# A change to a kernel

A Trainium2 kernel in raw Bass. Each change is traced through the code before it is run; then its result is given, and at the end why.

## The inputs

From the reference program:

~~~python
D_MODEL = 1024
BATCH = 1
SEQ = 512
DEPTH = 1
D_MIX = D_MODEL
ATTN_WIDTH = D_MIX // 2
HEAD_DIM = 64
N_HEADS = ATTN_WIDTH // HEAD_DIM
CONV_WIDTH = D_MIX - ATTN_WIDTH
CONV_GROUPS = CONV_WIDTH // HEAD_DIM
CONV_K = 31
D_IN = 3 * ATTN_WIDTH + N_HEADS + 2 * CONV_WIDTH
D_FF = int(math.ceil((8 * D_MODEL / 3) / 256) * 256)
Q_BLOCK = 128
N_MOD = 6
EPS = 1e-6
DEPTH_2 = 2
N_A_LAYERS = DEPTH_2 // 2
N_B_LAYERS = DEPTH_2 - N_A_LAYERS
M_EXPAND = 2
M_D_INNER = M_EXPAND * D_MODEL
M_HEADDIM = 64
M_HEADS = M_D_INNER // M_HEADDIM
M_GROUPS = 4
M_D_STATE = 128
M_D_CONV = 4
M_CHUNK = 128
M_CONV_DIM = M_D_INNER + 2 * M_GROUPS * M_D_STATE
M_IN_DIM = 2 * M_D_INNER + 2 * M_GROUPS * M_D_STATE + M_HEADS
SB_HEAD_DIM = 64
SB_HEADS = D_MODEL // SB_HEAD_DIM
SB_WIDTH = SB_HEADS * SB_HEAD_DIM
SB_BLOCK = 128
_drawn_inputs = setup_inputs
def setup_inputs(seed=0):
    out = dict(first_inputs(seed))
    for name, value in second_inputs(seed + 1).items():
        if name != "x":
            out[name + "_2"] = value
    return out
def setup_inputs(seed=0):
    import zlib
    import numpy as np
    out = dict(_drawn_inputs(seed))
    spreads = {}
    factors = {'conv_b': 8.0,
     'conv_ln_g': 3.706,
     'conv_ln_b': 8.0,
     'mix_pre_g': 2.847,
     'mix_post_g': 3.576,
     'ffn_pre_g': 2.721,
     'ffn_post_g': 4.053,
     'ada_b': 3.491,
     'ada_b_2': 4.789,
     'norm_g_2': 2.669,
     'm_conv_b_2': 8.0,
     'm_d_2': 11.914,
     'm_norm_g_2': 4.145,
     'kv_ada_b_2': 8.0,
     'kv_norm_g_2': 8.0}
    for name, (base, spread) in spreads.items():
        noise = np.random.default_rng([zlib.crc32(name.encode()), seed]).standard_normal(out[name].shape)
        drawn = base * np.exp(spread * noise) if base else spread * noise
        out[name] = __import__('jax').numpy.asarray(drawn.astype(out[name].dtype))
    for name, factor in factors.items():
        out[name] = (out[name] * factor).astype(out[name].dtype)
    return out
~~~

## The kernel

This version passes the check below. Parts that the changes do not touch are left out, as marked.

~~~python
from contextlib import ExitStack
import numpy as np
import concourse.bass as bass
from concourse import mybir
F32 = mybir.dt.float32
F32R = mybir.dt.float32r
ALU = mybir.AluOpType
ACT = mybir.ActivationFunctionType
AX = mybir.AxisListType
P = 128
S = 512
TB = S // P
D = 1024
KT = D // P
# ... lines 15 to 34 left out
FIRST = {}
# ... lines 36 to 56 left out
def at(c, i):
    return c + 2 * i
# ... lines 59 to 69 left out
def build(nc, x_in, panels, ada, vecs, cst, w_f, w_dt, x_kept, ac_rows, out):
    ctx = ExitStack()
    with ctx:
        def sem(name):
            return ctx.enter_context(nc.semaphore(name))
# ... lines 75 to 85 left out
        wlo = sbuf(ctx, "wlo", [P, 2, 16, P], F32R)
# ... lines 87 to 96 left out
        ps = ctx.enter_context(nc.psum_tensor("ps", [P, 8, S], F32))
# ... lines 98 to 109 left out
        hi_split = sem("hi_split")
        lo_split = sem("lo_split")
        panels_used = sem("panels_used")
        pair_free = [sem("pair_free0"), sem("pair_free1")]
# ... lines 114 to 128 left out
        def load_panel(e, c, i):
            if c + (0 if isinstance(i, int) else 0) >= 2 or not isinstance(i, int):
                e.wait_ge(lo_split, at(c - 1, i))
            e.dma_start(raw[:, c % 2, :, :].rearrange("p t n -> p (t n)"),
                        panels[at(c, i)]).then_inc(w_landed[c % 2], 16)
        def load_ada(e, c, i):
            if c >= ADA_POOL + 2 or not isinstance(i, int):
                e.wait_ge(acc_ready, at(c - 1, i))
            e.dma_start(ada_raw[:, c % 2, :, :].rearrange("p k n -> p (k n)"),
                        ada[at(c, i)]).then_inc(ada_landed[c % 2], 16)
        def split_hi(e, c, i):
            e.wait_ge(w_landed[c % 2], (c // 2 + i + 1) * 16)
            if c >= 2 or not isinstance(i, int):
                e.wait_ge(panels_used, at(c - 1, i))
            e.activation(whi[:, c % 2, :, :], raw[:, c % 2, :, :], ACT.Copy).then_inc(hi_split, 1)
        def split_lo(e, c, i):
            e.wait_ge(hi_split, at(c + 1, i))
            e.tensor_tensor(wlo[:, c % 2, :, :], raw[:, c % 2, :, :], whi[:, c % 2, :, :].bitcast(F32),
                            ALU.subtract).then_inc(lo_split, 1)
        def ada_reduce(e, c, i, sums=None):
# ... lines 149 to 153 left out
            for width, before, done in ((4, ada_mul, ada_add), (2, ada_add, ada_add2), (1, ada_add2, acc_ready)):
                e.wait_ge(before, at(c + 1 - ADA_POOL, i))
                if width == 1 and sums is None:
                    e.wait_ge(mod_done, at(c - 1, i))
                part = ada_raw[:, c % 2, 0:width, :]
                e.tensor_tensor((ada_acc[:, c % 2, :] if sums is None else sums).unsqueeze(1) if width == 1 else part, part,
                                ada_raw[:, c % 2, width:2 * width, :], ALU.add).then_inc(done, 1)
        def ada_columns(e, c, i):
            e.wait_ge(acc_ready, at(c + 1, i))
# ... lines 163 to 167 left out
        def ada_rows(pe, n, c, src, bank, col=0, apart=2):
# ... lines 169 to 171 left out
            for half in range(2):
                for g in range(TB):
                    k = 2 * g + half
                    mm = pe.matmul(ps[32 * g:32 * g + 32, bank, col:col + 256], cs[:, which, k:k + 1].to_broadcast([P, 32]),
                                   src[:, k, :], start=half == 0, stop=half == 1, skip_group_check=True)
            mm.then_inc(rows_done, 1)
        def ada_keep(act, n, bank, col=0):
# ... lines 179 to 182 left out
        def ada_turn(pe, n, c, bank=MODB):
# ... lines 184 to 186 left out
                               start=True, stop=True)
            mm.then_inc(mod_done, 1)
        def read_mod(e, a0, a1, bank=MODB):
            e.wait_ge(mod_done, a1)
            lo, hi = 2 * a0, 2 * a1
# ... lines 192 to 210 stand in the diff
            def step(i, u):
                if load:
                    load_panel(e, c0 + u + 4, i)
                if hi:
                    split_hi(e, c0 + u + 2, i)
                if lo:
                    split_lo(e, c0 + u + 2, i)
# ... lines 218 to 224 left out
        nsem = {k: sem(k) for k in ("bank_done", "kept", "sq_ready", "ss_used", "std_ready", "rs_ready", "spread", "scaled",
                                    "x_new0", "x_new1", "ss_late", "y_scaled", "r_kept", "out_pool", "h0_ready", "hi_ready", "lo_ready", "coef_ready", "out_ready",
                                    "out_stored")}
        done = {k: 0 for k in nsem}
        warm = sbuf(ctx, "warm", [P, 8])
        rsq = sbuf(ctx, "rsq", [P, P])
        ORDER = [7, 6, 0, 1, 2, 3, 4, 5]
        SUMS_AFTER = {3: (0, 1, 2), 5: (3, 4), 7: (5, 6)}
        SPARE = {1: 0, 3: 1, 5: 3, 7: 5}
        def counting(**used):
            base = dict(done)
            for name, n in used.items():
                done[name] += n
            return lambda name, count: (nsem[name], base[name] + count)
        def token_sums(pe, no, s, j, sq, bank):
            pe.wait_ge(*no("sq_ready", s * KT + j + 1))
            for b in range(TB):
                mm = pe.matmul(ps[32 * b:32 * b + 32, bank, 0:P], ones[:, 0:32],
                               sq[:, (s * KT + j) % sq.shape[1], b * P:(b + 1) * P], start=j == 0, stop=j == KT - 1,
                               skip_group_check=True)
            mm.then_inc(nsem["ss_used"], 1)
        HALF = (slice(0, S // 2), slice(S // 2, S))
        ROWS = (slice(0, P // 2), slice(P // 2, P))
        def half_sums(pe, a, bank, src, first, final):
            for i in range(2):
                b = 2 * a + i
                mm = pe.matmul(ps[32 * b:32 * b + 32, bank, 0:P], ones[:, 0:32], src[:, i * P:(i + 1) * P], start=first,
                               stop=final, skip_group_check=True)
            return mm
        def half_std(act, a, bank):
            act.activation(rsq[ROWS[a], :], ps[ROWS[a], bank, 0:P], ACT.Sqrt, bias=eps[ROWS[a], 0:1],
                           scale=1.0 / D).then_inc(nsem["std_ready"], 1)
        def half_rs(dve, no, a):
            dve.wait_ge(*no("std_ready", a + 1))
            dve.reciprocal(rsq[ROWS[a], :], rsq[ROWS[a], :]).then_inc(nsem["rs_ready"], 1)
        def half_spread(pe, no, a, bank):
# ... lines 261 to 264 left out
            mm.then_inc(nsem["spread"], 1)
        def token_std(act, no, s, bank):
            act.wait_ge(*no("ss_used", (s + 1) * KT))
            act.activation(rsq[:], ps[:, bank, 0:P], ACT.Sqrt, bias=eps[:, 0:1],
                           scale=1.0 / D).then_inc(nsem["std_ready"], 1)
        def token_rs(dve, no, s):
            dve.wait_ge(*no("std_ready", s + 1))
            dve.reciprocal(rsq[:], rsq[:]).then_inc(nsem["rs_ready"], 1)
        def spread(pe, no, s, bank):
# ... lines 274 to 277 left out
            mm.then_inc(nsem["spread"], 1)
        def post_norm(post, gate, y, sq, last, late):
            N = nsem
            no = counting(bank_done=KT - 1, kept=KT, sq_ready=2 * KT, ss_used=2 * KT, std_ready=2, rs_ready=2, spread=2,
                          scaled=KT, x_new0=KT // 2, x_new1=KT // 2, coef_ready=1)
# ... lines 283 to 287 left out
            def on_pe(pe, part):
                for j, b in enumerate(ORDER):
                    part(b).then_inc(N["bank_done"] if j < KT - 1 else panels_used, 1)
# ... lines 291 to 336 left out
            def on_dve(dve):
# ... lines 338 to 344 left out
                dve.wait_ge(*no("spread", 1))
                for j, k in enumerate(ORDER):
                    part = ps[:, SPARE[j], :] if j % 2 else y[:, k, :]
                    dve.tensor_tensor(part, y[:, k, :], ps[:, ORDER[0], :], ALU.mult).then_inc(N["scaled"], 1)
                    if j % 2:
                        dve.wait_ge(*no("scaled", j + 1))
                        dve.tensor_tensor(x[:, k, :], x[:, k, :], part, ALU.add).then_inc(N["x_new1"], 1)
                split_lo(dve, last + 2, 0)
                token_rs(dve, no, 1)
                dve.wait_ge(*no("spread", 2))
                for r in range(2):
                    dve.wait_ge(*no(f"x_new{r}", KT // 2))
            def on_pool(pool):
                for j in range(0, KT, 2):
                    k = ORDER[j]
                    pool.wait_ge(*no("scaled", j + 1))
                    pool.tensor_tensor(x[:, k, :], x[:, k, :], y[:, k, :], ALU.add).then_inc(N["x_new0"], 1)
            return dict(pe=on_pe, act=on_act, coefs=coefs, mods=mods, dve=on_dve, pool=on_pool)
        def norm_coefs(dve, gain, sc, slot, k0=0, k1=KT):
            dve.scalar_tensor_tensor(out=coef[:, slot, k0:k1], in0=m(sc)[:, k0:k1], scalar=1.0, in1=gain[:, k0:k1],
                                     op0=ALU.add, op1=ALU.mult).then_inc(nsem["coef_ready"], 1)
        def pre_norm(gain, sc, sh, thi, tlo, h0, rs, slot=1, parts=1):
            N = nsem
# ... lines 368 to 392 left out
            def on_pe(pe, c, qc, k0=0, k1=KT):
                if k0 == 0:
                    pe.wait_ge(pair_free[qc % 2], qc // 2 + 1)
                    pe.wait_ge(lo_split, c + 1)
                for k in range(k0, k1):
                    for part, weights in ((0, (whi, wlo)), (1, (whi,))):
                        pe.wait_ge(*no("lo_ready" if part else "hi_ready", k + 1))
# ... lines 400 to 457 left out
        with ExitStack() as seg:
# ... lines 459 to 467 left out
            with nc.Block() as block:
# ... lines 469 to 484 left out
                def _(act):
# ... lines 486 to 490 left out
                    for k in range(KT):
                        act.activation(xsq[:, k, :], x[:, k, :], ACT.Square).then_inc(nsem["sq_ready"], 1)
                    act.wait_ge(pair_free[0], 1)
# ... lines 494 to 510 left out
                def _(dve):
                    dve.memset(eps[:], EPS).then_inc(pair_free[0], 1)
                    dve.memset(coef[:], 0.0).then_inc(pair_free[1], 1)
# ... lines 514 to 518 left out
                    for i in range(TB):
# ... lines 520 to 525 left out
                        if i == 0:
                            dve.wait_ge(*x0("spread", 1))
# ... lines 528 to 568 left out
        with ExitStack() as kept:
            with ExitStack() as seg:
# ... lines 571 to 618 left out
                def conv_taps(dve, n0, n1):
                    for n in range(n0, min(n1, len(TAPS))):
                        j, tap = TAPS[n]
                        w = v("conv_w", j * CK + tap)
                        src = u[:, j, tap:tap + S]
# ... lines 624 to 633 left out
                with nc.Block() as block:
                    @block.sync
                    def _(sp):
# ... lines 637 to 639 left out
                        for kind, j in ((one[0], int(one[1:])) for one in order):
# ... lines 641 to 643 left out
                            else:
                                sp.wait_ge(lo_split, j - 1)
# ... lines 646 to 656 left out
                    def _(pe):
# ... lines 658 to 666 left out
                        def logits(n):
# ... lines 668 to 670 left out
                            if n == 0:
                                pe.wait_ge(pair_free[0], 4)
                                pe.wait_ge(pair_free[1], 4)
# ... lines 674 to 702 left out
                        def values(n):
                            t, qb = units[n]
                            pe.wait_ge(A["pt"], n + 1)
                            if n == 0:
                                pe.wait_ge(pair_free[0], 5)
# ... lines 708 to 719 left out
                        def project(m):
                            H, r = divmod(m, KT)
                            name, c, b = HALVES[H]
                            if r == 0:
                                if b == 0:
                                    pe.wait_ge(lo_split, c + 1)
                                if H >= 2:
                                    pe.wait_ge(A["hfree"], H - 1)
                                else:
                                    pe.wait_ge(pair_free[0], 5)
# ... lines 730 to 745 left out
                        def out_part(r, b, k2):
                            src = (qhi, qlo) if r < 2 else (hhi, hlo)
# ... lines 748 to 1065 left out
        with ExitStack() as kept:
# ... lines 1067 to 1072 left out
            with ExitStack() as seg:
# ... lines 1074 to 1086 left out
                with nc.Block() as block:
# ... lines 1088 to 1146 left out
                    def _(pe):
# ... lines 1148 to 1155 left out
                        def product(c, i, kt, b, k2):
                            for j, (w, part) in enumerate(PASSES):
                                src = (fhi, flo)[part]
                                mm = pe.matmul(ps[:, b, :], w[:, c % 2, k2 * 8 + b, :],
                                               src[:, kt, :] if isinstance(i, int) else src[:, bass.ds(kt + i * 4, 1), :],
                                               start=kt == 0 and j == 0, stop=kt == FT - 1 and j == 2,
                                               skip_group_check=True)
# ... lines 1163 to 1179 left out
        with ExitStack() as seg:
# ... lines 1181 to 1196 left out
            c0, q0, cm = FIRST["z"], 44, FIRST["m_out"]
# ... lines 1198 to 1238 left out
            with ExitStack() as tmp:
# ... lines 1240 to 1279 left out
                with nc.Block() as block:
# ... lines 1281 to 1306 left out
                    def _(pe):
# ... lines 1308 to 1333 left out
                        def squares(g):
                            if g >= 2:
                                pe.wait_ge(G["scaled"], 4 * (g - 1))
                            for t in range(4 * g, 4 * g + 4):
                                pe.wait_ge(G["sq"], t + 1)
                                for b in range(TB):
                                    mm = pe.matmul(ps[32 * b:32 * b + 32, 4 + g % 2, 0:P], ones[:, 0:32],
                                                   gsq[:, t % 4, b * P:(b + 1) * P], start=t % 4 == 0, stop=t % 4 == 3,
                                                   skip_group_check=True)
                                mm.then_inc(G["ss"], 1)
                        def group_spread(g):
# ... lines 1345 to 1349 left out
                            mm.then_inc(G["spread"], 1)
# ... lines 1351 to 1427 left out
                        def m_panel(k):
                            half, g = divmod(k, MG)
                            cp = cm + k
                            pe.wait_ge(lo_split, cp + 1)
                            if k == MG:
                                pe.wait_ge(G["scaled"], MT)
# ... lines 1434 to 1457 left out
                        for k in range(2 * MG - 1):
                            m_panel(k)
                            for t in {4: (0, 1), 5: (2, 3)}.get(k, ()):
                                pe.wait_ge(*no("x_new1", 4))
                                pe.wait_ge(*no("sq_ready", t + 1))
                                for a in range(2):
                                    half_sums(pe, a, 2 + a, xsq[:, t % 2, HALF[a]], t == 0,
                                              False).then_inc(nsem["ss_late" if a else "ss_used"], 1)
                        def late_sums(a, i):
                            n = i if a == 0 or i == 0 else 3 + i
                            pe.wait_ge(*no("sq_ready", 5 + n))
                            half_sums(pe, a, 2 + a, LATE_SQ[0][:, HALF[a]] if i == 0 else LATE_SQ[n], False,
                                      i == 3).then_inc(nsem["ss_late" if a else "ss_used"], 1)
                        k = 2 * MG - 1
                        pe.wait_ge(lo_split, cm + k + 1)
                        for n, (a, t) in enumerate(LATE):
                            if a == 1:
                                pe.wait_ge(*no("x_new1", 2 + n))
                            for j in range(4):
                                mm = m_part(k, j, t - 4, slice(0, S) if a is None else HALF[a])
                            mm.then_inc(nsem["bank_done"] if n < 6 else panels_used, 1)
# ... lines 1479 to 1486 left out
                        pe.wait_ge(pair_free[kq % 2], kq // 2 + 1)
                        pe.wait_ge(lo_split, kp + 1)
# ... lines 1489 to 1504 left out
                    def _(act):
                        act.activation(aneg[:, 0:1], v("a_log"), ACT.Exp).then_inc(dt_seq, 1)
                        def conv_step(i, r):
                            pair = (qx + r) % 2
                            act.wait_ge(panels_used, at(cx + r + 1, i))
# ... lines 1510 to 1530 left out
                        def take_z(p):
# ... lines 1532 to 1536 left out
                            act.activation(dst, ps[:, 2 * pair:2 * pair + 2, :],
                                           ACT.Copy).then_inc(pair_free[pair], 1)
                        def silu_z(p):
                            dst = x[:, 2 * p:2 * p + 2, :] if p < 4 else zb[:, 2 * p - 8:2 * p - 6, :]
                            act.wait_ge(pair_free[(q0 + p) % 2], (q0 + p) // 2 + 2)
# ... lines 1542 to 1548 left out
                        def x_square(act, t):
                            act.wait_ge(*no("x_new1", t + 1))
# ... lines 1551 to 1553 left out
                            act.activation(xsq[:, t % 2, :], x[:, t, :], ACT.Square).then_inc(nsem["sq_ready"], 1)
                        def late_square(n):
                            a, t = LATE[n]
                            cols = slice(0, S) if a is None else HALF[a]
                            act.wait_ge(*no("x_new1", 5 + n))
                            act.activation(LATE_SQ[n], x[:, t, cols], ACT.Square).then_inc(nsem["sq_ready"], 1)
                        def kv_high(a, k):
                            n = a * KT + k
                            act.wait_ge(*no("h0_ready", n + 1))
                            act.activation(hhi[:, k, HALF[a]], kv_h0(n), ACT.Identity,
                                           bias=m("kvsh")[:, k:k + 1]).then_inc(nsem["hi_ready"], 1)
# ... lines 1565 to 1656 left out
                    def _(dve):
# ... lines 1658 to 1660 left out
                        def conv_step(i, r):
# ... lines 1662 to 1676 left out
                            dve.sem_inc(pair_free[pair], 1)
# ... lines 1678 to 1718 left out
                        for c in range(TB):
# ... lines 1720 to 1748 left out
                            for g in range(MG):
# ... lines 1750 to 1772 left out
                                if c == TB - 1:
# ... lines 1774 to 1782 left out
                                    if g == MG - 1:
                                        for n in range(NN - 3, NN):
                                            for p in taken_at(n):
                                                split_lo(dve, c0 + p + 2, 0)
# ... lines 1787 to 1800 left out
                        split_lo(dve, cm + 2, 0)
                        norm_lo(dve, 2)
                        group_rs(dve, 3)
                        split_lo(dve, cm + 3, 0)
# ... lines 1805 to 1808 left out
                        def x_step(t):
                            dve.wait_ge(panels_used, cm + MG)
                            dve.scalar_tensor_tensor(out=x[:, t, :], in0=ps[:, t, :], scalar=m("mg")[:, t:t + 1],
                                                     in1=x[:, t, :], op0=ALU.mult,
                                                     op1=ALU.add).then_inc(nsem["x_new1"], 1)
                        def late_step(n):
                            a, t = LATE[n]
                            cols = slice(0, S) if a is None else HALF[a]
                            if n < 6:
                                dve.wait_ge(*no("bank_done", n + 1))
                            else:
                                dve.wait_ge(panels_used, cm + 2 * MG)
                            dve.scalar_tensor_tensor(out=x[:, t, cols], in0=ps[:, t, cols], scalar=m("mg")[:, t:t + 1],
                                                     in1=x[:, t, cols], op0=ALU.mult,
                                                     op1=ALU.add).then_inc(nsem["x_new1"], 1)
                        def kv_low(a, k):
                            n = a * KT + k
                            dve.wait_ge(*no("hi_ready", n + 1))
                            dve.scalar_tensor_tensor(out=hlo[:, k, HALF[a]], in0=kv_h0(n), scalar=m("kvsh")[:, k:k + 1],
                                                     in1=hhi[:, k, HALF[a]].bitcast(F32), op0=ALU.add,
                                                     op1=ALU.subtract).then_inc(nsem["lo_ready"], 1)
                        def kv_norm(a, k):
# ... lines 1831 to 1833 left out
                            dve.scalar_tensor_tensor(out=kv_h0(n), in0=x[:, k, HALF[a]], scalar=coef[:, 1, k:k + 1],
                                                     in1=ps[:, 7 - a, HALF[a]], op0=ALU.mult,
                                                     op1=ALU.mult).then_inc(nsem["h0_ready"], 1)
                            if k >= 1:
                                kv_low(a, k - 1)
                        for k in range(2, MT // 2 - 1):
                            split_lo(dve, cm + k + 2, 0)
# ... lines 1841 to 1845 left out
                        half_rs(dve, no, 0)
                        late_step(5)
                        dve.wait_ge(*no("coef_ready", 1))
                        dve.wait_ge(*no("x_new1", 8))
                        dve.wait_ge(*no("spread", 1))
                        for k in range(KT):
# ... lines 1852 to 1854 left out
                            if k == 5:
                                half_rs(dve, no, 1)
                        kv_low(0, KT - 1)
                        dve.wait_ge(*no("x_new1", 11))
                        dve.wait_ge(*no("spread", 2))
# ... lines 1860 to 1866 stand in the diff
            v2 = sbuf(seg, "v2", [P, TB, D])
            QS = 3
            qhi = sbuf(seg, "qhi", [P, QS, S], F32R)
            qlo = sbuf(seg, "qlo", [P, QS, S], F32R)
            h2hi = sbuf(seg, "h2hi", [P, KT, S], F32R)
# ... lines 1872 to 1877 left out
            og = x[:, 6:8, :]
            amt = ada_raw[:, 0, :, :].rearrange("p k n -> p (k n)").rearrange("p (a h s) -> p a h s", a=2, h=2)
            z2 = ada_raw[:, 1, :, :].rearrange("p k n -> p (k n)").rearrange("p (a s) -> p a s", a=4)
            rest = sbuf(seg, "rest", [P, 2, 2, S + 1])
            h0 = rest[:, 0, :, 0:S]
# ... lines 1883 to 1892 stand in the diff
            fsq = v2[:].rearrange("p a (b s) -> p (a b) s", b=2)
            B = {k: sem("b_" + k) for k in ("own", "z_done", "sig", "keep", "rest", "am", "t_done", "amt",
                                            "pv_done", "og", "ohi", "olo", "half", "khi", "qhi", "qfree", "zsig",
                                            "zfree")}
            sb0 = FIRST["sb_out"]
# ... lines 1898 to 1907 left out
            with nc.Block() as block:
                @block.sync
                def _(sp):
# ... lines 1911 to 1913 left out
                    for j in range(4, 6):
                        sp.wait_ge(lo_split, c0 + j - 1)
                        sp.dma_start(raw[:, (c0 + j) % 2, :, :].rearrange("p t n -> p (t n)"),
                                     panels[place(j)]).then_inc(w_landed[(c0 + j) % 2], 16)
                    sp.dma_start(x_kept, x[:]).then_inc(x_stored, 16)
                    for j in range(6, 20):
                        sp.wait_ge(lo_split, c0 + j - 1)
                        sp.dma_start(raw[:, (c0 + j) % 2, :, :].rearrange("p t n -> p (t n)"),
                                     panels[place(j)]).then_inc(w_landed[(c0 + j) % 2], 16)
# ... lines 1923 to 1935 stand in the diff
                    for r in range(2):
                        ada_reduce(pool, NADA - 2 + r, 0)
                    for n in range(NU):
                        nk = (n % TB + 1) * P
                        pool.wait_ge(B["rest"], n + 1)
                        pool.tensor_tensor(sig[:, n % 3, :, 0:nk], sig[:, n % 3, :, 0:nk],
                                           rest[:, n % 2, :, S - nk + 1:S + 1], ALU.mult).then_inc(B["am"], 1)
                    for a in range(2):
                        pool.wait_ge(*fin("r_kept", a + 1))
                        for i, j in enumerate(BY_POOL):
                            k = ORDER[j]
                            pool.wait_ge(*fin("y_scaled", 3 * a + i + 1))
                            pool.tensor_tensor(y[:, k, HALF[a]], y[:, k, HALF[a]], r_kept[:, a, :],
                                               ALU.mult).then_inc(nsem["out_pool"], 1)
                @block.tensor
                def _(pe):
# ... lines 1952 to 1958 left out
                    def logits(n):
# ... lines 1960 to 1962 left out
                        if n == 0:
                            pe.wait_ge(pair_free[1], (q0 + 7) // 2 + 2)
# ... lines 1965 to 1968 left out
                        for u, (q, k) in enumerate(((qhi, khi), (qhi, klo), (qlo, khi))):
                            for e in range(2):
                                r0 = HD * e
                                mm = pe.matmul(ps[:, 2 + e, 0:nw], q[r0:r0 + HD, t % QS, qb * P:nk],
                                               k[r0:r0 + HD, t, 0:nw], start=u == 0, stop=u == 2, skip_group_check=True)
# ... lines 1974 to 1983 left out
                    def values(n):
# ... lines 1985 to 1990 left out
                        for kb in range(qb + 1):
                            for e in range(2):
                                h, r0 = 2 * t + e, HD * e
                                mm = pe.matmul(ps[r0:r0 + HD, 4 if t % 2 else 7, qb * P:(qb + 1) * P],
                                               v2[:, kb, h * HD:(h + 1) * HD],
                                               amt[:, n % 2, e, kb * P:(kb + 1) * P],
                                               start=kb == 0, stop=kb == qb, skip_group_check=True)
                        mm.then_inc(B["pv_done"], 1)
                    def project(n, kt):
                        mh, r = divmod(n, STEPS)
                        name, i, b, c = half_of(mh)
                        if r == 0 and kt == 0:
                            if b == 0:
                                pe.wait_ge(lo_split, c + 1)
                            if mh == 0:
                                pe.wait_ge(pair_free[0], (q0 + 8) // 2 + 2)
# ... lines 2007 to 2013 left out
                        for u, (w, part) in enumerate(PASSES):
                            mm = pe.matmul(ps[:, b, :], w[:, c % 2, 2 * k + b, :], (h2hi, h2lo)[part][:, k, :],
# ... lines 2016 to 2020 left out
                    def out_part(r, b, k2i, cols=slice(0, S)):
                        for u, (w, part) in enumerate(PASSES):
                            mm = pe.matmul(ps[:, b, cols], w[:, (sb0 + r) % 2, k2i * 8 + b, :],
                                           (hhi, hlo)[part][:, 2 * r + k2i, cols],
                                           start=(r == 0 and k2i == 0 and u == 0),
                                           stop=(r == KT // 2 - 1 and k2i == 1 and u == 2),
                                           skip_group_check=True)
# ... lines 2028 to 2031 left out
                    for n in range(NU + 3):
# ... lines 2033 to 2037 left out
                        elif n < HALVES * STEPS + 2:
                            b = n - HALVES * STEPS
                            if b == 0:
                                pe.wait_ge(lo_split, sb0 + 1)
# ... lines 2042 to 2044 left out
                        elif n < NU:
                            if n == HALVES * STEPS + 2:
                                pe.wait_ge(lo_split, sb0 + 2)
# ... lines 2048 to 2074 left out
                    pe.wait_ge(lo_split, sb0 + 3)
                    pe.wait_ge(B["olo"], 6)
                    for k2i in range(2):
                        for b in range(8):
                            mm = out_part(2, b, k2i)
                    mm.then_inc(panels_used, 1)
# ... lines 2081 to 2086 stand in the diff
                    for j in range(2):
                        for k2i in range(2):
                            mm = out_part(3, ORDER[j], k2i)
                        mm.then_inc(nsem["bank_done"], 1)
                    for j in range(2, KT):
                        for k2i in range(2):
                            mm = out_part(3, ORDER[j], k2i, HALF[0])
                        mm.then_inc(nsem["bank_done"], 1)
# ... lines 2095 to 2100 stand in the diff
                            mm = out_part(3, ORDER[j], k2i, HALF[1])
                        mm.then_inc(nsem["bank_done"] if j < KT - 1 else panels_used, 1)
                        if j == 2:
                            for t in range(4, KT):
                                final_sums(0, t)
# ... lines 2106 to 2112 stand in the diff
                    half_spread(pe, fin, 1, ORDER[1])
                @block.scalar
                def _(act):
                    for j in range(9):
                        pair = (q0 + j) % 2
                        act.wait_ge(panels_used, c0 + j + 1)
                        bank = ps[:, 2 * pair:2 * pair + 2, :]
                        if j in (4, 5, 6, 8):
                            r = min(j - 4, 3)
                            act.activation(v2[:, :, r * 256:(r + 1) * 256],
                                           bank.rearrange("p a (b c) -> p (a b) c", b=2),
                                           ACT.Copy).then_inc(pair_free[pair], 1)
# ... lines 2125 to 2181 left out
                    def square(a, j, cols):
                        act.wait_ge(*fin("x_new1", read_at(a, j)))
                        act.activation(fsq[:, j, cols], x[:, ORDER[j], cols], ACT.Square).then_inc(nsem["sq_ready"], 1)
                    def gain(a, j):
                        k = ORDER[j]
                        act.activation(y[:, k, HALF[a]], x[:, k, HALF[a]], ACT.Copy,
                                       scale=v("final", k)).then_inc(nsem["y_scaled"], 1)
                    def keep_rs(a):
                        act.wait_ge(*fin("spread", a + 1))
                        act.activation(r_kept[:, a, :], ps[:, ORDER[a], HALF[a]], ACT.Copy).then_inc(nsem["r_kept"], 1)
                    for j in range(2):
                        square(0, j, slice(0, S))
                    for j in range(2, KT):
                        square(0, j, HALF[0])
                    act.wait_ge(*fin("ss_used", KT))
                    half_std(act, 0, ORDER[0])
                    for j in range(2, KT - 1):
# ... lines 2199 to 2206 stand in the diff
                        gain(1, j)
# ... lines 2208 to 2213 stand in the diff
                    for j in range(9):
                        pair = (q0 + j) % 2
                        bank = ps[:, 2 * pair:2 * pair + 2, :]
                        if j < 4:
                            dve.wait_ge(B["khi"], j + 1)
                            dve.tensor_tensor(klo[:, 2 * j:2 * j + 2, :], bank,
                                              khi[:, 2 * j:2 * j + 2, :].bitcast(F32),
                                              ALU.subtract).then_inc(pair_free[pair], 1)
                        elif j == 7:
                            dve.wait_ge(B["qhi"], 1)
                            dve.scalar_tensor_tensor(out=qlo[:, 0:2, :], in0=bank, scalar=scale,
                                                     in1=qhi[:, 0:2, :].bitcast(F32), op0=ALU.mult,
                                                     op1=ALU.subtract).then_inc(pair_free[pair], 1)
                        if j < 8:
                            split_lo(dve, c0 + j + 2, 0)
# ... lines 2229 to 2233 left out
                    def turn_half(mh):
# ... lines 2235 to 2246 left out
                        if b == 1:
                            split_lo(dve, c + 2, 0)
# ... lines 2249 to 2259 left out
                    for n in range(NU + 6):
# ... lines 2261 to 2268 left out
                        if n == 0:
                            split_lo(dve, c0 + 10, 0)
# ... lines 2271 to 2276 left out
                    for r in range(2, 4):
                        split_lo(dve, sb0 + r, 0)
                    dve.wait_ge(x_back, 32)
                    def x_step(a, j, cols):
                        k = ORDER[j]
                        if read_at(a, j) < 14:
                            dve.wait_ge(*fin("bank_done", read_at(a, j)))
                        else:
                            dve.wait_ge(panels_used, sb0 + 4)
                        dve.scalar_tensor_tensor(out=x[:, k, cols], in0=ps[:, k, cols], scalar=m("sg")[:, k:k + 1],
                                                 in1=x[:, k, cols], op0=ALU.mult, op1=ALU.add).then_inc(nsem["x_new1"], 1)
                    def scaled(a, j):
                        k = ORDER[j]
                        dve.scalar_tensor_tensor(out=y[:, k, HALF[a]], in0=x[:, k, HALF[a]], scalar=v("final", k),
                                                 in1=ps[:, ORDER[a], HALF[a]], op0=ALU.mult,
                                                 op1=ALU.mult).then_inc(nsem["out_ready"], 1)
                    for j in range(2):
                        x_step(0, j, slice(0, S))
                    for j in range(2, KT):
                        x_step(0, j, HALF[0])
                    for j in range(2, KT):
# ... lines 2298 to 2311 stand in the diff
                        scaled(1, j)
def _tiles(a):
    return a.reshape(-1, P).T
def _in_panel(w):
    return w.reshape(KT, P, 2, P).transpose(1, 0, 2, 3).reshape(P, 2048)
def _in_panels(w):
# ... lines 2318 to 2330 left out
def kernel(**inputs):
# ... lines 2332 to 2354 left out
    vectors = dict(
# ... lines 2356 to 2387 left out
~~~

## The check

Each version is built for the chip and then run in the instruction-level simulator with its race detector on. The run must end, and the outputs must be finite and agree with the reference within bounds. A version can fail by a data race, a semaphore race, a deadlock, NaN or inf, wrong values, a read of memory that it has not written, or a refusal by the build. The simulator fills memory that was never written with NaN and refuses most reads of bytes that still belong to an earlier tile. The race detector takes semaphore waits and drains, with what follows from them, as order. Queue order serves between TensorE's matmuls and transposes, except in the row-tile case below; on another engine it does not order a compute instruction's write after an earlier compute instruction's read, whatever the distance. It also counts as data races, when nothing orders them, two engines on one PSUM bank and 32-partition quadrant, reads included; two matmuls from different row tiles of one tiling mode into one bank and quadrant; and two Pool instructions in which different Q7 cores both read or both write the same 16 partitions, the cores being counted from each operand's start partition. A wait on an engine's compute instruction covers its earlier compute instructions. Most reads of SBUF or PSUM bytes last written under another tensor's name are refused, padding included.

## Change 1, to the kernel above

~~~diff
--- before.py
+++ after.py
@@ -192,19 +192,28 @@
             e.tensor_tensor(mod[:, lo:hi], ps[:, bank, lo:hi], v("ada_b")[:, lo:hi], ALU.add).then_inc(mod_read, 1)
         PASSES = ((whi, 0), (whi, 1), (wlo, 0))
         def in_panel(e, c, qc, i, src, by_token):
-            e.wait_ge(lo_split, at(c + 1, i))
-            e.wait_ge(pair_free[qc % 2], qc // 2 + 1 + i)
-            for b in range(TB if by_token else 2):
-                for k in range(KT):
-                    for n, (w, part) in enumerate(PASSES):
-                        flags = dict(start=(k == 0 and n == 0), stop=(k == KT - 1 and n == 2))
-                        if by_token:
+            if by_token:
+                e.wait_ge(lo_split, at(c + 1, i))
+                e.wait_ge(pair_free[qc % 2], qc // 2 + 1 + i)
+                for b in range(TB):
+                    for k in range(KT):
+                        for n, (w, part) in enumerate(PASSES):
                             o = ps[:, 2 * (qc % 2) + b // 2, (b % 2) * 256:(b % 2) * 256 + 256]
-                            mm = e.matmul(o, src[part][:, k, b * P:(b + 1) * P],
-                                          w[:, c % 2, 2 * k:2 * k + 2, :], **flags)
-                        else:
-                            mm = e.matmul(ps[:, 2 * (qc % 2) + b, :], w[:, c % 2, 2 * k + b, :],
-                                          src[part][:, k, :], **flags)
+                            mm = e.matmul(o, src[part][:, k, b * P:(b + 1) * P], w[:, c % 2, 2 * k:2 * k + 2, :],
+                                          start=(k == 0 and n == 0), stop=(k == KT - 1 and n == 2))
+            else:
+                e.wait_ge(hi_split, at(c + 1, i))
+                e.wait_ge(pair_free[qc % 2], qc // 2 + 1 + i)
+                for b in range(2):
+                    for k in range(KT):
+                        for n, (w, part) in enumerate(PASSES[:2]):
+                            e.matmul(ps[:, 2 * (qc % 2) + b, :], w[:, c % 2, 2 * k + b, :], src[part][:, k, :],
+                                     start=(k == 0 and n == 0), stop=False, skip_group_check=True)
+                e.wait_ge(lo_split, at(c + 1, i))
+                for b in range(2):
+                    for k in range(KT):
+                        mm = e.matmul(ps[:, 2 * (qc % 2) + b, :], wlo[:, c % 2, 2 * k + b, :], src[0][:, k, :],
+                                      start=False, stop=k == KT - 1, skip_group_check=True)
             mm.then_inc(panels_used, 1)
         def stream(e, name, *, load=False, hi=False, lo=False, keep_last=0):
             c0, n = FIRST[name], COUNT[name]
@@ -1860,7 +1869,6 @@
                         for k in range(KT):
                             kv_norm(1, k)
                         kv_low(1, KT - 1)
-                        split_lo(dve, cm + 9, 0)
         with ExitStack() as seg:
             y, khi, klo = shared_sbuf(seg, ("y", [P, KT, S], F32),
                                       [("khi", [P, KT, S], F32R), ("klo", [P, KT, S], F32R)])
@@ -1883,10 +1891,9 @@
             pre4 = pre_norm(v("norm2", KT, KT), "ssc", "ssh", h2hi, h2lo, h0,
                             ((HALF[0], ps[:, 7, HALF[0]]), (HALF[1], ps[:, 6, HALF[1]])), slot=2)
             fin = counting(bank_done=13, x_new1=14, sq_ready=14, ss_used=KT, ss_late=KT, std_ready=2, rs_ready=2, spread=2,
-                           y_scaled=6, r_kept=2, out_ready=10, out_pool=6, out_stored=16 * 2 * KT)
+                           y_scaled=6, r_kept=2, out_ready=10, out_pool=6, out_stored=16 * KT)
             BY_POOL = (2, 4, 6)
             BY_DVE = (0, 1, 3, 5, 7)
-            STORES = [(a, j) for a in range(2) for j in (0, 2, 1, 4, 3, 6, 5, 7)]
             r_kept = rest[:, 0, :, 0:S // 2]
             def read_at(a, j):
                 return j + 1 if j < 2 or a == 0 else j + 7
@@ -1923,13 +1930,15 @@
                     sp.wait_ge(B["t_done"], NU)
                     sp.wait_ge(B["olo"], KT)
                     sp.dma_start(x[:], x_kept).then_inc(x_back, 16)
-                    for a, j in STORES:
-                        if j in BY_POOL:
-                            sp.wait_ge(*fin("out_pool", 3 * a + BY_POOL.index(j) + 1))
-                        else:
-                            sp.wait_ge(*fin("out_ready", 5 * a + BY_DVE.index(j) + 1))
-                        sp.dma_start(out[ORDER[j]][:, HALF[a]], y[:, ORDER[j], HALF[a]]).then_inc(nsem["out_stored"], 16)
-                    sp.wait_ge(*fin("out_stored", 16 * 2 * KT))
+                    for a in range(2):
+                        for j in range(0, KT, 2):
+                            if j in BY_POOL:
+                                sp.wait_ge(*fin("out_pool", 3 * a + BY_POOL.index(j) + 1))
+                            sp.wait_ge(*fin("out_ready", 5 * a + BY_DVE.index(j + 1) + 1))
+                            k = min(ORDER[j], ORDER[j + 1])
+                            sp.dma_start(out[k:k + 2].rearrange("k p s -> p k s")[:, :, HALF[a]],
+                                         y[:, k:k + 2, HALF[a]]).then_inc(nsem["out_stored"], 16)
+                    sp.wait_ge(*fin("out_stored", 16 * KT))
                 @block.gpsimd
                 def _(pool):
                     pre4["all_low"](pool)
@@ -2081,6 +2090,8 @@
                     pe.wait_ge(lo_split, sb0 + 4)
                     pe.wait_ge(B["olo"], 8)
                     def final_sums(a, j):
+                        if (a, j) == (1, 0):
+                            pe.wait_ge(*fin("x_new1", 2))
                         pe.wait_ge(*fin("sq_ready", read_at(a, j)))
                         half_sums(pe, a, ORDER[a], fsq[:, j, HALF[a]], j == 0,
                                   j == KT - 1).then_inc(nsem["ss_late" if a else "ss_used"], 1)
@@ -2095,6 +2106,8 @@
                         if j == 5:
                             for t in range(4):
                                 final_sums(0, t)
+                                if t < 2:
+                                    final_sums(1, t)
                     for j in range(2, KT):
                         pe.wait_ge(*fin("x_new1", j + 1))
                         for k2i in range(2):
@@ -2106,7 +2119,7 @@
                         if j == 5:
                             half_spread(pe, fin, 0, ORDER[0])
                         if j == 6:
-                            for t in range(6):
+                            for t in range(2, 6):
                                 final_sums(1, t)
                     for t in (6, 7):
                         final_sums(1, t)
@@ -2199,8 +2212,9 @@
                         square(1, j, HALF[1])
                         if j - 2 < len(BY_POOL):
                             gain(0, BY_POOL[j - 2])
+                        if j == 5:
+                            keep_rs(0)
                     square(1, KT - 1, HALF[1])
-                    keep_rs(0)
                     act.wait_ge(*fin("ss_late", KT))
                     half_std(act, 1, ORDER[1])
                     for j in BY_POOL:
@@ -2208,6 +2222,7 @@
                     keep_rs(1)
                 @block.vector
                 def _(dve):
+                    split_lo(dve, c0 + 1, 0)
                     dve.memset(own[:, 0:S - P], 0.0).then_inc(B["own"], 1)
                     dve.tensor_copy(own[:, S - P:S], ident).then_inc(B["own"], 1)
                     dve.memset(rest[:, :, :, S:S + 1], 0.0).then_inc(B["own"], 1)
@@ -2298,14 +2313,16 @@
                         x_step(1, j, HALF[1])
                         if j == 3:
                             half_rs(dve, fin, 0)
+                        if j == 6:
+                            dve.wait_ge(*fin("x_new1", KT))
+                            dve.wait_ge(*fin("spread", 1))
+                            dve.wait_ge(*fin("r_kept", 1))
+                            for t in BY_DVE[:3]:
+                                scaled(0, t)
+                    for t in BY_DVE[3:]:
+                        scaled(0, t)
+                    half_rs(dve, fin, 1)
                     dve.wait_ge(*fin("x_new1", 14))
-                    dve.wait_ge(*fin("spread", 1))
-                    dve.wait_ge(*fin("r_kept", 1))
-                    for j in BY_DVE[:2]:
-                        scaled(0, j)
-                    half_rs(dve, fin, 1)
-                    for j in BY_DVE[2:]:
-                        scaled(0, j)
                     dve.wait_ge(*fin("spread", 2))
                     dve.wait_ge(*fin("r_kept", 2))
                     for j in BY_DVE:
~~~

### Trace

1. Hunks in order.
 - `in_panel`: the `by_token` branch keeps its waits. The other branch waits `hi_split`, runs the two `whi` passes on banks 2*(qc%2)+b, then waits `lo_split` and runs the `wlo` pass.
 - End of the m_out block: `split_lo(dve, cm + 9, 0)` removed.
 - `fin`: `out_stored` becomes 16*KT; `STORES` removed.
 - SP: 16 stores become 8, each of two tiles.
 - PE: `final_sums(1, 0)` and `(1, 1)` move before the second-half products, with a new wait on `x_new1`. The later loop becomes `range(2, 6)`.
 - ACT: `keep_rs(0)` moves to after `square(1, 5)`.
 - DVE: `split_lo(dve, c0 + 1, 0)` is put first in the last block. Three `scaled(0, t)` move to after `x_step(1, 6)`, and `half_rs(1)` follows all of `scaled(0, ·)`.

2. `in_panel` accumulation. Take qc even: banks 0 and 1. For b=0, k=0, n=0 has `start=True`, and the other 15 hi-weight matmuls add. Bank 1 has its own start. The `wlo` pass then adds 8 matmuls per bank with `start=False`, and k=7 stops the group. By the Trainium skill's PSUM page, `first_mm` clears one bank over the quadrants written, so opening bank 1 leaves bank 0's bits alone. The 24 products per bank are the same three passes, with float32 order changed only. `mm` is assigned in the last loop before `mm.then_inc(panels_used, 1)`.

3. Do weights and moving tiles exist before the early matmuls? `split_hi` increments `hi_split` once per panel, so at(c+1, i) covers panel c. `wlo` is read only after the `lo_split` wait. Could `whi` be overwritten while `split_lo` still reads it? `split_hi(c+2)` waits `panels_used` c+1. That increment comes from a matmul behind the `lo_split` c+1 wait, so the subtract has finished. The same chain guards `wlo` before `split_lo(c+2)`.

4. The old `lo_split` wait also covered earlier DVE work, such as writes of `src[1]`. Is that cover lost? In the printed `on_pe`, the opening panel of a norm waits `"lo_ready" if part else "hi_ready"` to k+1 for every k. A later `in_panel` stands behind those waits in PE's stream. Those lo parts also follow the DVE reads of the spread. For the last block's kv panels, `hhi`/`hlo` are written in the block before, and PE already takes its opening kv panel there. Some call sites are left out, but no printed call reads a lo part without this cover. `pair_free` still stands before the first matmul, so bank reuse keeps its guard.

5. The moved split. The loop `for k in range(2, MT // 2 - 1)` gives cm+4 to cm+8. The last block's loop splits c0+2 at j=0. With eight m_out panels, c0 = cm+8 and cm+9 = c0+1: each panel is still split once, in order. The new call needs `hi_split` c0+2. ACT's copy for that panel needs `panels_used` cm+8, which the last m_out product supplies.

6. Does anything in the earlier block need `lo_split` = cm+10? PE's printed wait is `pe.wait_ge(lo_split, kp + 1)`, the opening kv panel, served by `split_lo(cm + 8)`. The risk is SP: `load_panel` for c0+3 waits `lo_split` c0+2, which now exists only in the next block. If that load sits in the earlier block, SP never reaches its end. The last block's visible loads start at j=4; the three SP lines before them and the earlier block's SP body are left out. This stays an open risk that no printed line confirms.

7. PE's early sums. After the first-half products j=2..5, `final_sums(1, 0)` writes bank ORDER[1]=6, partitions 64-127, columns 0:128. The last reader of bank 6 is `x_step(0, 1)`, the second `x_new1` increment, and `pe.wait_ge(*fin("x_new1", 2))` covers it. `sq_ready` 1 alone would cover only the first. `fsq[:, 0, HALF[1]]` comes from `square(0, 0, slice(0, S))`, so `read_at(1, 0)`=1 is right; (1, 1) waits 2. No later `out_part` writes bank 6. Sums t=0,1, then 2..5, then 6,7 make eight `ss_late` increments, with start at 0 and stop at 7. Interleaving with (0, t) uses bank 7, so neither start clears the other's bits.

8. Cycle check on the tail. `half_spread(0)` runs after PE's second-half j=5. It needs `rs_ready` 1, from DVE at j=3; that needs `std_ready` 1, from `ss_used` 8, complete after PE's j=2.
 ACT reaches `keep_rs(0)` after `square(1, 5)`, which needs `x_new1` 12, that is `x_step(1, 5)`.
 DVE after `x_step(1, 6)` waits `x_new1` 8, `spread` 1, `r_kept` 1: all behind finished DVE work or PE work up to j=6. PE's j=6 sums stop at t=5, needing `sq_ready` 12, also before `keep_rs(0)`. So DVE proceeds to `x_step(1, 7)`, which releases `square(1, 7)`, `ss_late` 8 and `half_std(1)`. The circle does not close.

9. Bank collisions there. `scaled(0, t)` reads bank 7 on DVE, after `r_kept` 1 says ACT's read ended. PE meanwhile writes banks 4, 5 and 6. ACT's `half_std(1)` and `keep_rs(1)` use bank 6, and DVE reads bank 6 only after `spread` 2 and `r_kept` 2. The x bytes read by `scaled(0, ·)` are HALF[0], ordered by `x_new1` >= 8; `x_step(1, 7)` writes HALF[1].

10. `r_kept` is written earlier than before, over `rest`. Pool's last `am` read precedes the attention values and the output projection on PE, and `keep_rs(0)` follows `spread` 1 from PE. Pool waits `r_kept` and `y_scaled`; gains are still counted 1..3 then 4..6.

11. Stores. Pairs (7,6), (0,1), (2,3), (4,5) give k=6, 0, 2, 4. j=0 waits `out_ready` 5a+2, covering both tiles. j=2 waits `out_pool` 3a+1 and `out_ready` 5a+3; j=6 waits 3a+3 and 5a+5. DVE's order stays 0,1,3,5,7, so the counts match. Destination and source are both [128, 2, 256], with partition as dim 0 on the SBUF side. Eight DMAs times 16 give 128 = 16*KT, the final wait.

12. `split_lo` ahead of the memsets on DVE waits only on ACT work of the earlier block. Its bytes are `raw`, `whi` and `wlo`, not those of the memsets.

13. Weighing. The riskiest new access is the early write of bank 6, closed by `pe.wait_ge(*fin("x_new1", 2))`. The moved `scaled(0, ·)` reads are closed by `r_kept` 1. The one remaining danger is a hang, if an unprinted SP load of c0+3 stands in the earlier block. The printed lines establish no fault, so the forecast is a pass.

Verdict before the run: it passes the check (chance of passing: 72 in 100).

### Result

The version passed the check. It also gave the right result on a Trainium2 chip.

## Why change 1 passed

A near version failed with a data race:

~~~text
PsumBankConflict: PSUM bank conflict (core 0): PE WRITE(ps) and the earlier DVE READ(ps) both use PSUM bank 6, partitions 64-95, and nothing orders them: the earlier instruction is DVE instruction #979 and engine PE is only synchronized with DVE instructions through #978.
[cut]
~~~

From that version to this one:

~~~diff
--- before.py
+++ after.py
@@ -2091,4 +2091,6 @@
                     pe.wait_ge(B["olo"], 8)
                     def final_sums(a, j):
+                        if (a, j) == (1, 0):
+                            pe.wait_ge(*fin("x_new1", 2))
                         pe.wait_ge(*fin("sq_ready", read_at(a, j)))
                         half_sums(pe, a, ORDER[a], fsq[:, j, HALF[a]], j == 0,
~~~

The change could most easily have broken where `final_sums(1, 0)` moves up to follow the first-half products. It makes PE write `ps[..., ORDER[1], 0:P]`, bank 6, at partitions 64 to 127. The last reader of that bank is DVE's `x_step(0, 1)`, which takes all of `ps[:, 6, :]` and gives the second `x_new1` increment.

The wait that was already there, `sq_ready` to `read_at(1, 0)` = 1, rests on `square(0, 0)`, and that waits `x_new1` 1. So it covers `x_step(0, 0)`, the bank 7 reader, and not the next DVE instruction. The added `pe.wait_ge(*fin("x_new1", 2))` covers both.

The near version lacks just those two lines. Its message names a PE write and a DVE read on bank 6, partitions 64-95, with PE synchronized only through #978 while the reader is #979: likely `x_step(0, 0)` and `x_step(0, 1)`. Partitions 64-95 fit the first matmul of `half_sums` with a=1, b=2.

The deciding rule is that two engines on one PSUM bank and quadrant must be ordered. The check states it, the message applies it, and the Trainium skill's PSUM page gives it for the hardware.

The trace in hindsight. The forecast was right. Step 7 decided it: it named bank 6, the second `x_new1` increment and the point that `sq_ready` 1 covers only the first.

Step 9's "PE meanwhile writes banks 4, 5 and 6" is wrong about bank 4: with DVE past `x_step(1, 6)`, PE's remaining product is j=7, bank ORDER[7]=5, besides the bank 6 sums; bank 4 was finished before that `x_step`. The conclusion, no bank 7 overlap, stands.

Step 6 left a hang open on unprinted SP lines; the pass settles it. Step 4 rested partly on left-out call sites, step 10 on left-out `am` consumers; the pass settles both for the simulator, and the chip run gave the right result.

To carry over. When an accumulation into a reused PSUM bank is moved earlier, find the bank's last reader on another engine and check that a wait counts up to that very instruction, since a wait on a neighbouring result may stop one short.
